# A change to a kernel

A Trainium2 kernel in raw Bass. Each change is traced through the code before it is run; then its result is given, and at the end why.

## The inputs

From the reference program:

~~~python
D_MODEL = 1024
BATCH = 1
SEQ = 256
DEPTH = 1
HEAD_DIM = 64
DSWA_PATTERNS = ((128, 1), (512, 4), (2048, 16))
DSWA_HEADS_PER_GROUP = 4
DSWA_GROUPS = len(DSWA_PATTERNS)
DSWA_HEADS = DSWA_GROUPS * DSWA_HEADS_PER_GROUP
FOX_HEADS = 8
ATTN_BLOCK = 128
NUM_BUCKETS = 32
MAX_DISTANCE = 2048
N_EXPERTS = 32
TOP_K = 4
D_FF_EXPERT = D_MODEL
SWIGLU_LIMIT = 7.0
SWIGLU_ALPHA = 1.702
EXPERT_BLOCK = 256
RMS_EPS = 1e-6
NEG_INF = -1e30
DSWA_WIDTH = DSWA_HEADS * HEAD_DIM
DSWA_OUT_WIDTH = DSWA_HEADS_PER_GROUP * HEAD_DIM
FOX_WIDTH = FOX_HEADS * HEAD_DIM
IN_PROJ_WIDTH = 3 * DSWA_WIDTH + 3 * FOX_WIDTH + FOX_HEADS + 2 * D_MODEL
kernel_name = "hybrid_dilated_fox_moe_layer"
_drawn_inputs = setup_inputs
def setup_inputs(seed: int = 0) -> dict:
    key = jax.random.key(seed)
    ks = jax.random.split(key, 20)
    f32 = jnp.float32
    nrm = lambda k, shape, s: jax.random.normal(k, shape, f32) * s
    return {
        "x": nrm(ks[0], (BATCH, SEQ, D_MODEL), 1.0),
        "ln1_g": 1.0 + nrm(ks[1], (DEPTH, D_MODEL), 0.02),
        "w_in": nrm(ks[2], (DEPTH, D_MODEL, IN_PROJ_WIDTH), D_MODEL ** -0.5),
        "b_forget": jnp.linspace(1.0, 6.0, FOX_HEADS, dtype=f32)[None, :] + nrm(ks[3], (DEPTH, FOX_HEADS), 0.1),
        "b_gate": nrm(ks[4], (DEPTH, 2 * D_MODEL), 0.1),
        "q_norm_a": 1.0 + nrm(ks[5], (DEPTH, HEAD_DIM), 0.02),
        "k_norm_a": 1.0 + nrm(ks[6], (DEPTH, HEAD_DIM), 0.02),
        "q_norm_b": 1.0 + nrm(ks[7], (DEPTH, HEAD_DIM), 0.02),
        "k_norm_b": 1.0 + nrm(ks[8], (DEPTH, HEAD_DIM), 0.02),
        "rel_bias": nrm(ks[9], (NUM_BUCKETS, DSWA_HEADS), 0.5),
        "w_branch_a": nrm(ks[10], (DEPTH, DSWA_OUT_WIDTH, D_MODEL), DSWA_OUT_WIDTH ** -0.5),
        "w_branch_b": nrm(ks[11], (DEPTH, FOX_WIDTH, D_MODEL), FOX_WIDTH ** -0.5),
        "w_out": nrm(ks[12], (DEPTH, D_MODEL, D_MODEL), D_MODEL ** -0.5),
        "ln2_g": 1.0 + nrm(ks[13], (DEPTH, D_MODEL), 0.02),
        "w_router": nrm(ks[14], (DEPTH, D_MODEL, N_EXPERTS), D_MODEL ** -0.5),
        "b_router": nrm(ks[15], (DEPTH, N_EXPERTS), 0.01),
        "w_gate_up": nrm(ks[16], (DEPTH, N_EXPERTS, D_MODEL, 2 * D_FF_EXPERT), D_MODEL ** -0.5),
        "b_gate_up": nrm(ks[17], (DEPTH, N_EXPERTS, 2 * D_FF_EXPERT), 0.01),
        "w_down": nrm(ks[18], (DEPTH, N_EXPERTS, D_FF_EXPERT, D_MODEL), D_FF_EXPERT ** -0.5),
        "b_down": nrm(ks[19], (DEPTH, N_EXPERTS, D_MODEL), 0.01),
    }
def setup_inputs(seed=0):
    import zlib
    import numpy as np
    out = dict(_drawn_inputs(seed))
    spreads = {}
    factors = {'ln1_g': 2.784,
     'b_gate': 2.881,
     'q_norm_a': 6.904,
     'k_norm_a': 4.896,
     'q_norm_b': 7.674,
     'k_norm_b': 3.592,
     'b_gate_up': 23.79,
     'b_down': 27.471,
     'ln2_g': 2.683,
     'b_router': 4.064}
    for name, (base, spread) in spreads.items():
        noise = np.random.default_rng([zlib.crc32(name.encode()), seed]).standard_normal(out[name].shape)
        drawn = base * np.exp(spread * noise) if base else spread * noise
        out[name] = __import__('jax').numpy.asarray(drawn.astype(out[name].dtype))
    for name, factor in factors.items():
        out[name] = (out[name] * factor).astype(out[name].dtype)
    return out
~~~

## The kernel

This version passes the check below. Parts that the changes do not touch are left out, as marked.

~~~python
from contextlib import ExitStack
import numpy as np
import concourse.bass as bass
from concourse import mybir
F32 = mybir.dt.float32
I32 = mybir.dt.int32
U32 = mybir.dt.uint32
ALU = mybir.AluOpType
ACT = mybir.ActivationFunctionType
AX_X = mybir.AxisListType.X
P = 128
D = 1024
SEQ = 256
TT = SEQ // P
KB = D // P
HD = 64
GROUPS, SLOTHEADS = 3, 4
AH = GROUPS * SLOTHEADS
AW = AH * HD
FH = 8
FW = FH * HD
EPS = 1e-6
NEG = -1e30
NB = 32
NE = 32
TOPK = 4
LIMIT, ALPHA = 7.0, 1.702
SLOTS = 64
MAXPASS = SEQ // SLOTS
BIG = 10000.0
RING = 6
SLOT = 4096
BANK = 512
QKW = 2 * AW + 2 * FW
VW = AW + FW
IN_CHUNKS = [
# ... lines 37 to 49 left out
NQK = 6
NIN = len(IN_CHUNKS)
NSMALL = 12
GATE0 = 8
QK_BATCHES = [(0, 4, 0), (4, 2, 0), (6, 4, 1), (10, 2, 1), (12, 4, 2), (16, 4, 3)]
FLIP_AT = 2
TOEP = 2 * P + P
PAIRS = ([("a", t, s) for t in range(TT) for s in (0, 2)]
         + [("b", t, s) for t in range(TT) for s in (0, 2, 4, 6)])
NPAIR = len(PAIRS)
NPA = 2 * TT
NU = 2 * NPAIR
NUA = 2 * NPA
def keys(p):
    return (PAIRS[p][1] + 1) * P
def width(p):
    return keys(p) * (GROUPS if PAIRS[p][0] == "a" else 1)
def blocks(p):
    kind, t, _ = PAIRS[p]
    return [(i, g, k) for i in range(2) for g in range(GROUPS if kind == "a" else 1) for k in range(t + 1)]
PIECES = [(p, blocks(p)[n:n + 4]) for p in range(NPAIR) for n in range(0, len(blocks(p)), 4)]
NGATE = TT * (NIN - GATE0)
def attention_order():
    order, filled = [], 0
    def fill(count):
        nonlocal filled
        for _ in range(min(count, NGATE * KB - filled)):
            order.append(("fill", filled))
            filled += 1
# ... lines 79 to 86 left out
        for i, (v, _) in enumerate(PIECES):
# ... lines 88 to 95 left out
ATTENTION = attention_order()
def build(nc, a, out):
    with ExitStack() as ctx:
        def sb(name, shape, dt=F32):
            return ctx.enter_context(nc.sbuf_tensor(name, shape, dt))
        def sem(name):
            return ctx.enter_context(nc.semaphore(name))
        ring = [sb(f"ring{i}", [P, SLOT]) for i in range(RING)]
        ps = [ctx.enter_context(nc.psum_tensor(f"ps{i}", [P, 2 * BANK], F32)) for i in range(4)]
        def bank(i):
            return ps[i // 2][:, (i % 2) * BANK:(i % 2 + 1) * BANK]
        xres = sb("xres", [P, TT, D])
        reg_n = sb("reg_n", [P, TT * D])
        reg_t = sb("reg_t", [P, KB * SEQ])
        reg_a = sb("reg_a", [P, TT * QKW])
        reg_b = sb("reg_b", [P, TT * QKW])
        vals = sb("vals", [P, TT, VW])
        gates = sb("gates", [P, TT, 2 * D])
        reg_r = sb("reg_r", [P, AH * SEQ])
        h = reg_n[:, :].rearrange("p (t d) -> p t d", t=TT)
        gate_bias = reg_n[:, :]
        merged = h
        xflat = xres[:, :, :].rearrange("p t d -> p (t d)")
# ... lines 119 to 121 left out
        hT = reg_t[:, :].rearrange("p (k s) -> p k s", k=KB)
        oT = reg_t[:, 0:6 * SEQ].rearrange("p (k s) -> p k s", k=6)
        qk = reg_a[:, :].rearrange("p (t d) -> p t d", t=TT)
        sq = reg_b[:, 2048:2048 + TT * BANK].rearrange("p (t d) -> p t d", t=TT)
        qkT = reg_b[:, :].rearrange("p (k s) -> p k s", k=QKW // P)
        mT = reg_b[:, 0:KB * SEQ].rearrange("p (k s) -> p k s", k=KB)
        bgu = reg_b[:, 2048:4096]
        bdown = reg_b[:, 4096:5120]
        toep = reg_r[:, :].rearrange("p (h c) -> p h c", h=AH)
        prod = reg_r[:, 0:2048].rearrange("p (i b c) -> p i b c", i=2, b=2)
        onehot = reg_b[0:NB, 0:TOEP]
        rmask = reg_b[0:AH, TOEP:2 * TOEP]
        rrow = reg_b[0:AH, 2 * TOEP:3 * TOEP]
        rel = reg_b[0:NB, 3 * TOEP:3 * TOEP + AH]
        vflat = vals[:, :, :].rearrange("p t d -> p (t d)")
# ... lines 137 to 139 left out
        GT = vflat[0:NE, 2 * hw:2 * hw + SEQ]
        logits, mask, G, posm = (vflat[:, 3 * hw + i * TT * NE:3 * hw + (i + 1) * TT * NE]
                                 .rearrange("p (t e) -> p t e", t=TT) for i in range(4))
        at = [0]
        def take(n):
            at[0] += n
            assert at[0] <= TT * QKW
            return reg_a[:, at[0] - n:at[0]]
        probs = [take(2 * GROUPS * SEQ).rearrange("p (i c) -> p i c", i=2) for _ in range(2)]
        probsT = [take(BANK) for _ in range(4)]
        at[0] = 0
        xT = take(KB * SLOTS).rearrange("p (k s) -> p k s", k=KB)
        glu_g, glu_u, glu_s, mid = [take(2 * P) for _ in range(4)]
        midT = take(4 * P).rearrange("p (j b s) -> p j b s", j=2, b=2)
        yb = take(BANK)
        pick = take(TT * SLOTS).rearrange("p (t s) -> p t s", t=TT)
        gpick = take(TT * P).rearrange("p (t s) -> p t s", t=TT)
        gpickT = take(TT * P)
        sel_e = take(SLOTS)
        cols = take(5)
        take(3)
        table = take(5 * (MAXPASS * NE + 1)).rearrange("p (e c) -> p e c", c=5)
        zeros = h[:, 0, 0:SEQ]
        ident = sb("ident", [P, P])
        anti = sb("anti", [P, P])
        ones = sb("ones", [P, P])
# ... lines 166 to 169 left out
        slot_no = sb("slot_no", [P, P])
# ... lines 171 to 198 left out
        cmax = sb("cmax", [P, 1])
        over = sb("over", [P, MAXPASS - 1])
        more = sb("more", [P, 1])
        counts = sb("counts", [P, 2], I32)
        scratch = nc.dram_tensor("rel_rows", [AH * TOEP], F32, kind="Internal")
        landed = [sem(f"landed{i}") for i in range(RING)]
        used = sem("used")
        x_in, g1_in, rel_op_in, small_in = sem("x_in"), sem("g1_in"), sem("rel_op_in"), sem("small_in")
        gbias_in, ebias_in, x2_in = sem("gbias_in"), sem("ebias_in"), sem("x2_in")
        consts = sem("consts")
        sq1, var1, std1, rstd1, h_ok, hT_ps, hT_ok = (sem(n) for n in (
# ... lines 210 to 220 left out
        oT_ps, oT_act, oT_dve, br_ps, br_mul, merged_ok = (sem(n) for n in (
            "oT_ps", "oT_act", "oT_dve", "br_ps", "br_mul", "merged_ok"))
        mT_ps, mT_ok, wo_ps, x1_ok = (sem(n) for n in ("mT_ps", "mT_ok", "wo_ps", "x1_ok"))
# ... lines 224 to 226 left out
            "lg_ps", "lg_ok", "tops", "topm", "gexp2", "rt", "mask_ok"))
        pos_ps, GT_ps, GT_ok, tab_ok, cnt_ok = (sem(n) for n in ("pos_ps", "GT_ps", "GT_ok", "tab_ok", "cnt_ok"))
        zero_ok = sem("zero_ok")
        col_ok, pick_ok, xg_ps, xg_ok, gp_ps, gp_ok = (sem(n) for n in (
            "col_ok", "pick_ok", "xg_ps", "xg_ok", "gp_ps", "gp_ok"))
        gu_ps, g_ok, sig_ok, u_ok, ug_ok, mid_ok, midT_ps, midT_ok = (sem(n) for n in (
            "gu_ps", "g_ok", "sig_ok", "u_ok", "ug_ok", "mid_ok", "midT_ps", "midT_ok"))
        dn_ps, yb_ok, scat = sem("dn_ps"), sem("yb_ok"), sem("scat")
        fin, stored = sem("fin"), sem("stored")
        n_pre = NIN + 4
        lands = [[16 * (i // RING + 1)] for i in range(n_pre)]
        extra = {NIN % RING: NIN}
        def landing(n):
            s = n % RING
            return 16 * (n // RING + 1) + (16 if s in extra and n >= extra[s] else 0)
        pre_land = [max([landing(n) for n in range(n_pre) if n % RING == s]) for s in range(RING)]
        PER = 6
        def eslot(c):
            return (n_pre + c) % RING
        w_in = a["w_in"][0]
        def expert_load(eng, e, c):
            slot = ring[eslot(c)]
            if c < 4:
                j, kh = c // 2, c % 2
                src = a["w_gate_up"][0][bass.ds(e, 1)].rearrange(
                    "o (p k) (w j c) -> p (o k) w j c", k=KB, w=2, j=2)[:, kh * 4:kh * 4 + 4, :, j, :]
                dst = slot[:, :].rearrange("p (k w c) -> p k w c", k=4, w=2)
                for w in range(2):
                    eng.dma_start(dst[:, :, w, :], src[:, :, w, :]).then_inc(landed[eslot(c)], 16)
            else:
                kh = c - 4
                src = a["w_down"][0][bass.ds(e, 1)].rearrange("o (k p) c -> p (o k) c", p=P)[:, kh * 4:kh * 4 + 4, :]
                eng.dma_start(slot[:, :].rearrange("p (k c) -> p k c", k=4), src).then_inc(landed[eslot(c)], 16)
        def eland(c):
            return 32 if c < 4 else 16
        block = ctx.enter_context(nc.Block())
        @block.sync
        def _(sp):
            for t in range(TT):
                sp.dma_start(xres[:, t, :], a["x"][0, t * P:(t + 1) * P, :]).then_inc(x_in, 16)
            for n, (c0, w, _) in enumerate(IN_CHUNKS):
                if n >= RING:
                    sp.wait_ge(proj, 2 * (n - RING + 1))
                sp.dma_start(ring[n % RING][:, 0:KB * w].rearrange("p (k c) -> p k c", k=KB),
                             w_in.rearrange("(p k) c -> p k c", k=KB)[:, :, c0:c0 + w]).then_inc(landed[n % RING], 16)
            def in_chunk_read(n):
                if n < GATE0:
                    sp.wait_ge(proj, 2 * (n + 1))
                else:
                    sp.wait_ge(gate_ps, TT * (n - GATE0 + 1))
            wbr = [(NIN, 0, a["w_branch_a"][0], 0, 2), (NIN, 2, a["w_branch_b"][0], 0, 2),
                   (NIN + 1, 0, a["w_branch_b"][0], 2, 2), (NIN + 2, 0, a["w_out"][0], 0, 4),
                   (NIN + 3, 0, a["w_out"][0], 4, 4)]
            for n, k0, w, b0, nb in wbr:
                in_chunk_read(n - RING)
                sp.dma_start(ring[n % RING][:, k0 * D:(k0 + nb) * D].rearrange("p (k c) -> p k c", k=nb),
                             w.rearrange("(k p) c -> p k c", p=P)[:, b0:b0 + nb, :]).then_inc(landed[n % RING], 16)
            for c in range(PER):
                if c < 2:
                    in_chunk_read(NIN - 2 + c)
                elif c < 4:
                    sp.wait_ge(br_ps, 2 * TT)
                else:
                    sp.wait_ge(wo_ps, 2 * TT)
                if c == 2:
                    sp.wait_ge(oT_ps, 2)
                    for t in range(TT):
                        sp.dma_start(xres[:, t, :], a["x"][0, t * P:(t + 1) * P, :]).then_inc(x2_in, 16)
                expert_load(sp, 0, c)
            def refill(t, e):
                for c in range(PER):
                    if c in (0, 2, 4):
                        sp.wait_ge(used, t * 3 + (c // 2 - 2))
                    elif c < 4:
                        sp.wait_ge(gu_ps, t * 2 + (c // 2 - 1))
                    else:
                        sp.wait_ge(dn_ps, t)
                    expert_load(sp, e, c)
            with sp.Fori(1, NE) as e:
                refill(e, e)
            sp.wait_ge(cnt_ok, 3)
            passes = sp.value_load(counts[0:1, 1:2], min_val=1, max_val=MAXPASS)
            with sp.If(passes > 1):
                with sp.Fori(1, passes) as q:
                    with sp.Fori(0, NE) as e:
                        refill(q * NE + e, e)
            for t in range(TT):
                sp.wait_ge(fin, t + 1)
                sp.dma_start(out[0, t * P:(t + 1) * P, :], xres[:, t, :]).then_inc(stored, 16)
            sp.wait_ge(stored, 16 * TT)
        @block.gpsimd
        def _(pool):
            pool.memset(ones[:, :], 1.0).then_inc(consts, 1)
            pool.memset(zeros, 0.0).then_inc(consts, 1)
            pool.wait_ge(consts, 2)
            pool.affine_select(out=ident[:, :], in_=zeros[:, 0:P], compare_op=ALU.not_equal, fill=1.0, base=0,
                               pattern=[[-1, P]], channel_multiplier=1).then_inc(consts, 1)
            pool.affine_select(out=tri_le[:, :], in_=ones[:, :], compare_op=ALU.is_ge, fill=0.0, base=0,
                               pattern=[[1, P]], channel_multiplier=-1).then_inc(consts, 1)
            pool.affine_select(out=tri_lt[:, :], in_=ones[:, :], compare_op=ALU.is_gt, fill=0.0, base=0,
                               pattern=[[1, P]], channel_multiplier=-1).then_inc(consts, 1)
            pool.affine_select(out=causal[:, :], in_=zeros, compare_op=ALU.is_ge, fill=NEG, base=P,
                               pattern=[[-1, SEQ]], channel_multiplier=1).then_inc(consts, 1)
            pool.iota(iota_i[:, :], pattern=[[0, 2], [1, SLOTS]], base=0, channel_multiplier=0).then_inc(consts, 1)
            pool.iota(exp_i[:, :], pattern=[[1, NE]], base=0, channel_multiplier=0).then_inc(consts, 1)
            pool.iota(thr_i[:, :], pattern=[[SLOTS, MAXPASS - 1]], base=SLOTS, channel_multiplier=0).then_inc(consts, 1)
            pool.wait_ge(consts, 9)
            pool.tensor_copy(slot_no[:, :], iota_i[:, :]).then_inc(consts, 1)
            pool.tensor_copy(exp_no[:, :], exp_i[:, :]).then_inc(consts, 1)
            pool.tensor_copy(thr[:, :], thr_i[:, :]).then_inc(consts, 1)
            pool.affine_select(out=anti[:, :], in_=zeros[:, 0:P], compare_op=ALU.not_equal, fill=1.0, base=1 - P,
                               pattern=[[1, P]], channel_multiplier=1).then_inc(consts, 1)
            for c in range(NQK):
                s0, w, _, d0 = [x for x in IN_CHUNKS[c][2] if x[2] == "qk"][0]
                for t in range(TT):
                    pool.wait_ge((ev_act, ev_dve)[t], c + 1)
                    if c:
                        pool.wait_ge(qsum, TT * c)
                    q = qk[:, t, d0:d0 + w]
                    pool.tensor_tensor(sq[:, t, 0:w], q, q, ALU.mult).then_inc(qsq, 1)
            pool.wait_ge(gbias_in, 16)
            for i in range(NGATE):
                pool.wait_ge(gate_raw, i + 1)
                o = (i // TT) * BANK
                g = gates[:, i % TT, o:o + BANK]
                pool.tensor_tensor(g, g, gate_bias[:, o:o + BANK], ALU.add).then_inc(gate_z, 1)
            pool.wait_ge(tab_ok, 1)
            pool.wait_ge(cnt_ok, 3)
            steps = pool.value_load(counts[0:1, 0:1], min_val=NE, max_val=MAXPASS * NE)
            def select(t, first):
                pool.tensor_copy(cols, table[:, bass.ds(t, 1), :].rearrange("p o c -> p (o c)")).then_inc(col_ok, 1)
                pool.wait_ge(col_ok, t + 1)
                if not first:
                    pool.wait_ge(xg_ps, t)
                    pool.wait_ge(gp_ps, t)
                    pool.wait_ge(gu_ps, 2 * t)
                pool.tensor_tensor(sel_e, ones[:, 0:SLOTS], cols[:, 4:5].to_broadcast([P, SLOTS]), ALU.mult)
                for tt in range(TT):
                    pool.tensor_scalar(pick[:, tt, :], slot_no[:, 0:SLOTS], cols[:, tt:tt + 1], None, ALU.is_equal)
                for tt in range(TT):
                    last = pool.tensor_scalar(gpick[:, tt, :], slot_no[:, :], cols[:, tt:tt + 1],
                                              cols[:, 2 + tt:3 + tt], ALU.is_equal, ALU.mult)
                last.then_inc(pick_ok, 1)
            select(0, True)
            with pool.Fori(0, steps) as t:
                pool.wait_ge(pick_ok, t + 1)
                select(t + 1, False)
        @block.scalar
        def _(act):
            act.dma_start(g1[:, :], a["ln1_g"][0].rearrange("(p k) -> p k", k=KB)).then_inc(g1_in, 16)
            for dst, src in ((rel, a["rel_bias"]), (onehot, a["bucket_onehot"]), (rmask, a["reach_mask"])):
                act.dma_start(dst, src).then_inc(rel_op_in, 16)
            small = [
                (fbias[:, :], a["b_forget"][0:1, :].to_broadcast([P, FH])),
# ... lines 381 to 460 left out
                               accum_out=esum[:, t:t + 1]).then_inc(gexp2, 1)
            act.wait_ge(GT_ps, 1)
            act.activation(GT, bank(5)[0:NE, 0:SEQ], ACT.Copy).then_inc(GT_ok, 1)
            act.wait_ge(cnt_ok, 3)
            steps = act.value_load(counts[0:1, 0:1], min_val=NE, max_val=MAXPASS * NE)
            act.wait_ge(gp_ps, 1)
            act.activation(gpickT, bank(7)[:, 0:TT * P], ACT.Copy).then_inc(gp_ok, 1)
            with act.Fori(0, steps) as t:
                for j in range(2):
                    act.wait_ge(g_ok, 2 * t + j + 1)
                    act.activation(glu_s, glu_g, ACT.Sigmoid, scale=ALPHA).then_inc(sig_ok, 1)
                for j in range(2):
                    act.wait_ge(midT_ps, 2 * t + j + 1)
                    act.activation(midT[:, j, :, :].rearrange("p b s -> p (b s)"), bank(7)[:, 0:2 * P],
                                   ACT.Copy).then_inc(midT_ok, 1)
                act.wait_ge(dn_ps, t + 1)
                act.activation(yb, bank(6), ACT.Copy).then_inc(yb_ok, 1)
                act.wait_ge(gp_ps, t + 2)
                act.wait_ge(scat, t + 1)
                act.activation(gpickT, bank(7)[:, 0:TT * P], ACT.Copy).then_inc(gp_ok, 1)
        @block.vector
        def _(dve):
            dve.memset(bdown[:, :], 0.0)
            dve.wait_ge(sq1, TT)
            dve.tensor_scalar(stat[:, 1, :], stat[:, 0, :], 1.0 / D, EPS, ALU.mult, ALU.add).then_inc(var1, 1)
            dve.wait_ge(std1, 1)
            dve.reciprocal(stat[:, 3, :], stat[:, 2, :]).then_inc(rstd1, 1)
# ... lines 488 to 666 left out
            dve.wait_ge(cnt_ok, 1)
            dve.tensor_scalar(over[:, :], thr[:, :], cmax[:, 0:1], None, ALU.is_lt).then_inc(rt, 1)
            dve.wait_ge(rt, 9)
            dve.tensor_reduce(more[:, :], over[:, :], AX_X, ALU.add).then_inc(rt, 1)
            dve.wait_ge(rt, 10)
            dve.tensor_scalar(counts[:, 0:1], more[:, :], float(NE), float(NE), ALU.mult, ALU.add).then_inc(cnt_ok, 1)
            dve.tensor_scalar(counts[:, 1:2], more[:, :], 1.0, None, ALU.add).then_inc(cnt_ok, 1)
            def gathered(t):
                dve.wait_ge(xg_ps, t + 1)
                dve.tensor_tensor(xT, bank(7).rearrange("p (k s) -> p k s", k=KB),
                                  g2[:, :].unsqueeze(2).to_broadcast([P, KB, SLOTS]), ALU.mult).then_inc(xg_ok, 1)
            dve.wait_ge(cnt_ok, 3)
            steps = dve.value_load(counts[0:1, 0:1], min_val=NE, max_val=MAXPASS * NE)
            gathered(0)
            with dve.Fori(0, steps) as t:
                for j in range(2):
                    dve.wait_ge(gu_ps, 2 * t + j + 1)
                    if j:
                        dve.wait_ge(mid_ok, 2 * t + 1)
# ... lines 686 to 693 left out
                    if j:
                        dve.wait_ge(midT_ps, 2 * t + 1)
                    dve.tensor_tensor(mid, glu_u, glu_s, ALU.mult).then_inc(mid_ok, 1)
                gathered(t + 1)
            dve.wait_ge(scat, steps)
            for t in range(TT):
                dve.tensor_tensor(xres[:, t, :], ps[t][:, :], xres[:, t, :], ALU.add).then_inc(fin, 1)
        @block.tensor
        def _(pe):
            dma_done = lambda n: pe.wait_ge(landed[n % RING], landing(n))
            pe.wait_ge(consts, 3)
            for i in range(4):
# ... lines 706 to 785 left out
            def turn(n):
                p, bs = PIECES[n]
                pe.wait_ge(pr_ok, 2 * p + 2)
                if n:
                    pe.wait_ge(pT_ok, n)
                for m, (i, g, k) in enumerate(bs):
                    o = g * keys(p) + k * P
                    last = pe.transpose(bank(4)[:, m * P:(m + 1) * P], probs[p % 2][:, i, o:o + P], ident[:, :])
                last.then_inc(pT_ps, 1)
# ... lines 795 to 848 left out
            for i in range(2 * TT):
                t, n = i // 2, i % 2
                pe.wait_ge(mT_ok, t + 1)
                for k in range(KB):
                    w = ring[(NIN + 2 + k // 4) % RING]
                    last = pe.matmul(bank(4 + i), mT[:, k, t * P:(t + 1) * P],
                                     w[:, (k % 4) * D + n * BANK:(k % 4) * D + (n + 1) * BANK],
                                     start=(k == 0), stop=(k == KB - 1))
                last.then_inc(wo_ps, 1)
            for i in range(4):
                t, half = i // 2, i % 2
# ... lines 860 to 886 left out
            def gather(t):
                pe.wait_ge(pick_ok, t + 1)
                for k in range(KB):
                    for tt in range(TT):
                        last = pe.matmul(bank(7)[:, k * SLOTS:(k + 1) * SLOTS],
                                         hn[:, tt, :].rearrange("p (q k) -> p k q", k=KB)[:, k, :], pick[:, tt, :],
                                         start=(tt == 0), stop=(tt == TT - 1))
                last.then_inc(xg_ps, 1)
            def turn_gates(t):
                pe.wait_ge(xg_ok, t + 1)
                for tt in range(TT):
                    last = pe.transpose(bank(7)[:, tt * P:(tt + 1) * P], gpick[:, tt, :], ident[:, :])
                last.then_inc(gp_ps, 1)
            def turn_mid(t, j):
                pe.wait_ge(mid_ok, 2 * t + j + 1)
                if j:
                    pe.wait_ge(midT_ok, 2 * t + 1)
                for b in range(2):
                    last = pe.transpose(bank(7)[:, b * P:(b + 1) * P], mid[:, b * P:(b + 1) * P], ident[:, :])
                last.then_inc(midT_ps, 1)
            def chunk(t, c):
                pe.wait_ge(landed[eslot(c)], t * eland(c) + (pre_land[eslot(c)] + eland(c)))
            def down(t, half):
                chunk(t, 4 + half)
                pe.wait_ge(midT_ok, 2 * t + half + 1)
                w = ring[eslot(4 + half)]
                for k in range(4):
                    for n in range(2):
                        last = pe.matmul(bank(6)[n * SLOTS:(n + 1) * SLOTS, :],
                                         midT[:, half, k % 2, (k // 2) * SLOTS:(k // 2 + 1) * SLOTS],
                                         w[:, k * D + n * BANK:k * D + (n + 1) * BANK],
                                         start=(half == 0 and k == 0), stop=(half == 1 and k == 3))
                last.then_inc((used, dn_ps)[half], 1)
            pe.wait_ge(cnt_ok, 3)
            steps = pe.value_load(counts[0:1, 0:1], min_val=NE, max_val=MAXPASS * NE)
            gather(0)
            turn_gates(0)
            with pe.Fori(0, steps) as t:
                pe.wait_ge(xg_ok, t + 1)
                for j in range(2):
                    gu = bank(4 + j)
                    for n in range(2):
                        pe.matmul(gu[n * SLOTS:(n + 1) * SLOTS, :], sel_e,
                                  bgu.rearrange("p (w j n c) -> p w j n c", w=2, j=2, n=2)[:, :, j, n, :],
                                  start=True, stop=False)
                    for kh in range(2):
                        chunk(t, 2 * j + kh)
                        w = ring[eslot(2 * j + kh)][:, :].rearrange("p (k w n c) -> p k w n c", k=4, w=2, n=2)
                        for k in range(4):
                            for n in range(2):
                                last = pe.matmul(gu[n * SLOTS:(n + 1) * SLOTS, :], xT[:, 4 * kh + k, :],
                                                 w[:, k, :, n, :], start=False, stop=(kh == 1 and k == 3))
                        if kh == 0:
                            last.then_inc(used, 1)
                    last.then_inc(gu_ps, 1)
                pe.wait_ge(gp_ok, t + 1)
                turn_mid(t, 0)
                down(t, 0)
                turn_mid(t, 1)
                down(t, 1)
                pe.wait_ge(midT_ok, 2 * t + 2)
                gather(t + 1)
                pe.wait_ge(yb_ok, t + 1)
                for tt in range(TT):
                    for n in range(2):
                        last = pe.matmul(bank(2 * tt + n), gpickT[n * SLOTS:(n + 1) * SLOTS, tt * P:(tt + 1) * P],
                                         yb[n * SLOTS:(n + 1) * SLOTS, :], start=False, stop=False,
                                         skip_group_check=True)
                last.then_inc(scat, 1)
                turn_gates(t + 1)
def _tables():
    max_exact, max_distance = NB // 2, 2048
    dist = 2 * P - 1 - np.arange(TOEP)
    n = np.maximum(dist, 0)
    large = max_exact + (np.log(np.maximum(n, 1).astype(np.float64) / max_exact) / np.log(max_distance / max_exact)
                         * (NB - max_exact)).astype(np.int64)
    bucket = np.where(n < max_exact, n, np.minimum(large, NB - 1))
    onehot = ((np.arange(NB)[:, None] == bucket[None, :]) & (dist >= 0)[None, :]).astype(np.float32)
    reach = np.zeros((AH, TOEP), np.float32)
    for g, (window, dilation) in enumerate(((128, 1), (512, 4), (2048, 16))):
        ok = (dist >= 0) & (dist % dilation == 0) & (dist <= window)
        reach[g * SLOTHEADS:(g + 1) * SLOTHEADS] = np.where(ok, 0.0, NEG)
    return onehot, reach
_INS = ["x", "ln1_g", "w_in", "b_forget", "b_gate", "q_norm_a", "k_norm_a", "q_norm_b", "k_norm_b", "rel_bias",
        "w_branch_a", "w_branch_b", "w_out", "ln2_g", "w_router", "b_router", "w_gate_up", "b_gate_up", "w_down",
        "b_down"]
def kernel(**inputs):
# ... lines 974 to 981 left out
    for name, v in given.items():
        arrays[f"in_{name}"] = v
        args[name] = nc.dram_tensor(f"in_{name}", v.shape, _mybir.dt.from_np(v.dtype), kind="ExternalInput").ap()
    out = nc.dram_tensor("out_0", (1, SEQ, D), F32, kind="ExternalOutput").ap()
# ... lines 986 to 989 left out
~~~

## The check

Each version is built for the chip and then run in the instruction-level simulator with its race detector on. The run must end, and the outputs must be finite and agree with the reference within bounds. A version can fail by a data race, a semaphore race, a deadlock, NaN or inf, wrong values, a read of memory that it has not written, or a refusal by the build. The simulator fills memory that was never written with NaN and refuses most reads of bytes that still belong to an earlier tile. The race detector takes semaphore waits and drains, with what follows from them, as order. Queue order serves between TensorE's matmuls and transposes, except in the row-tile case below; on another engine it does not order a compute instruction's write after an earlier compute instruction's read, whatever the distance. It also counts as data races, when nothing orders them, two engines on one PSUM bank and 32-partition quadrant, reads included; two matmuls from different row tiles of one tiling mode into one bank and quadrant; and two Pool instructions in which different Q7 cores both read or both write the same 16 partitions, the cores being counted from each operand's start partition. A wait on an engine's compute instruction covers its earlier compute instructions. Most reads of SBUF or PSUM bytes last written under another tensor's name are refused, padding included.

## Change 1, to the kernel above

~~~diff
--- before.py
+++ after.py
@@ -29,6 +29,7 @@
 MAXPASS = SEQ // SLOTS
 BIG = 10000.0
 RING = 6
+EXTRA = 3
 SLOT = 4096
 BANK = 512
 QKW = 2 * AW + 2 * FW
@@ -112,6 +113,8 @@
         vals = sb("vals", [P, TT, VW])
         gates = sb("gates", [P, TT, 2 * D])
         reg_r = sb("reg_r", [P, AH * SEQ])
+        slots = [r[:, :] for r in ring]
+        slots += [reg_b[:, 0:SLOT], gates[:, :, :].rearrange("p t d -> p (t d)"), reg_a[:, 0:SLOT]]
         h = reg_n[:, :].rearrange("p (t d) -> p t d", t=TT)
         gate_bias = reg_n[:, :]
         merged = h
@@ -124,11 +127,11 @@
         qk = reg_a[:, :].rearrange("p (t d) -> p t d", t=TT)
         sq = reg_b[:, 2048:2048 + TT * BANK].rearrange("p (t d) -> p t d", t=TT)
         qkT = reg_b[:, :].rearrange("p (k s) -> p k s", k=QKW // P)
-        mT = reg_b[:, 0:KB * SEQ].rearrange("p (k s) -> p k s", k=KB)
-        bgu = reg_b[:, 2048:4096]
-        bdown = reg_b[:, 4096:5120]
+        mT = hT
+        bgu = reg_r[:, 0:2 * D]
+        bdown = reg_r[:, 2 * D:3 * D]
         toep = reg_r[:, :].rearrange("p (h c) -> p h c", h=AH)
-        prod = reg_r[:, 0:2048].rearrange("p (i b c) -> p i b c", i=2, b=2)
+        prod = reg_a[:, 0:2048].rearrange("p (i b c) -> p i b c", i=2, b=2)
         onehot = reg_b[0:NB, 0:TOEP]
         rmask = reg_b[0:AH, TOEP:2 * TOEP]
         rrow = reg_b[0:AH, 2 * TOEP:3 * TOEP]
@@ -147,18 +150,16 @@
             return reg_a[:, at[0] - n:at[0]]
         probs = [take(2 * GROUPS * SEQ).rearrange("p (i c) -> p i c", i=2) for _ in range(2)]
         probsT = [take(BANK) for _ in range(4)]
-        at[0] = 0
-        xT = take(KB * SLOTS).rearrange("p (k s) -> p k s", k=KB)
-        glu_g, glu_u, glu_s, mid = [take(2 * P) for _ in range(4)]
-        midT = take(4 * P).rearrange("p (j b s) -> p j b s", j=2, b=2)
-        yb = take(BANK)
-        pick = take(TT * SLOTS).rearrange("p (t s) -> p t s", t=TT)
-        gpick = take(TT * P).rearrange("p (t s) -> p t s", t=TT)
-        gpickT = take(TT * P)
-        sel_e = take(SLOTS)
-        cols = take(5)
-        take(3)
-        table = take(5 * (MAXPASS * NE + 1)).rearrange("p (e c) -> p e c", c=5)
+        xT = reg_t[:, 0:KB * SLOTS].rearrange("p (k s) -> p k s", k=KB)
+        glu_g, glu_u, glu_s, mid = (reg_t[:, i * 2 * P:(i + 1) * 2 * P] for i in range(2, 6))
+        midT = reg_t[:, 12 * P:16 * P].rearrange("p (j b s) -> p j b s", j=2, b=2)
+        yb = vflat[:, 1024:1536]
+        gpick = vflat[:, 1536:1792].rearrange("p (t s) -> p t s", t=TT)
+        gpickT = vflat[:, 1792:2048]
+        pick = reg_b[:, SLOT:SLOT + TT * SLOTS].rearrange("p (t s) -> p t s", t=TT)
+        sel_e = reg_b[:, SLOT + 128:SLOT + 192]
+        cols = reg_b[:, SLOT + 192:SLOT + 197]
+        table = reg_b[:, SLOT + 200:SLOT + 200 + 5 * (MAXPASS * NE + 1)].rearrange("p (e c) -> p e c", c=5)
         zeros = h[:, 0, 0:SEQ]
         ident = sb("ident", [P, P])
         anti = sb("anti", [P, P])
@@ -199,10 +200,11 @@
         cmax = sb("cmax", [P, 1])
         over = sb("over", [P, MAXPASS - 1])
         more = sb("more", [P, 1])
-        counts = sb("counts", [P, 2], I32)
+        counts = sb("counts", [P, 3], I32)
         scratch = nc.dram_tensor("rel_rows", [AH * TOEP], F32, kind="Internal")
-        landed = [sem(f"landed{i}") for i in range(RING)]
+        landed = [sem(f"landed{i}") for i in range(RING + EXTRA)]
         used = sem("used")
+        sel_ok = sem("sel_ok")
         x_in, g1_in, rel_op_in, small_in = sem("x_in"), sem("g1_in"), sem("rel_op_in"), sem("small_in")
         gbias_in, ebias_in, x2_in = sem("gbias_in"), sem("ebias_in"), sem("x2_in")
         consts = sem("consts")
@@ -227,8 +229,8 @@
             "lg_ps", "lg_ok", "tops", "topm", "gexp2", "rt", "mask_ok"))
         pos_ps, GT_ps, GT_ok, tab_ok, cnt_ok = (sem(n) for n in ("pos_ps", "GT_ps", "GT_ok", "tab_ok", "cnt_ok"))
         zero_ok = sem("zero_ok")
-        col_ok, pick_ok, xg_ps, xg_ok, gp_ps, gp_ok = (sem(n) for n in (
-            "col_ok", "pick_ok", "xg_ps", "xg_ok", "gp_ps", "gp_ok"))
+        col_ok, pick_ok, gpick_ok, xg_ps, xg_ok, gp_ps, gp_ok = (sem(n) for n in (
+            "col_ok", "pick_ok", "gpick_ok", "xg_ps", "xg_ok", "gp_ps", "gp_ok"))
         gu_ps, g_ok, sig_ok, u_ok, ug_ok, mid_ok, midT_ps, midT_ok = (sem(n) for n in (
             "gu_ps", "g_ok", "sig_ok", "u_ok", "ug_ok", "mid_ok", "midT_ps", "midT_ok"))
         dn_ps, yb_ok, scat = sem("dn_ps"), sem("yb_ok"), sem("scat")
@@ -239,24 +241,24 @@
         def landing(n):
             s = n % RING
             return 16 * (n // RING + 1) + (16 if s in extra and n >= extra[s] else 0)
-        pre_land = [max([landing(n) for n in range(n_pre) if n % RING == s]) for s in range(RING)]
+        pre_land = [max([landing(n) for n in range(n_pre) if n % RING == s]) for s in range(RING)] + [0] * EXTRA
         PER = 6
-        def eslot(c):
-            return (n_pre + c) % RING
+        def eslot(c, odd):
+            return RING + c if odd and c < EXTRA else (n_pre + c) % RING
         w_in = a["w_in"][0]
-        def expert_load(eng, e, c):
-            slot = ring[eslot(c)]
+        def expert_load(eng, e, c, odd):
+            slot, done = slots[eslot(c, odd)], landed[eslot(c, odd)]
             if c < 4:
                 j, kh = c // 2, c % 2
                 src = a["w_gate_up"][0][bass.ds(e, 1)].rearrange(
                     "o (p k) (w j c) -> p (o k) w j c", k=KB, w=2, j=2)[:, kh * 4:kh * 4 + 4, :, j, :]
-                dst = slot[:, :].rearrange("p (k w c) -> p k w c", k=4, w=2)
+                dst = slot.rearrange("p (k w c) -> p k w c", k=4, w=2)
                 for w in range(2):
-                    eng.dma_start(dst[:, :, w, :], src[:, :, w, :]).then_inc(landed[eslot(c)], 16)
+                    eng.dma_start(dst[:, :, w, :], src[:, :, w, :]).then_inc(done, 16)
             else:
                 kh = c - 4
                 src = a["w_down"][0][bass.ds(e, 1)].rearrange("o (k p) c -> p (o k) c", p=P)[:, kh * 4:kh * 4 + 4, :]
-                eng.dma_start(slot[:, :].rearrange("p (k c) -> p k c", k=4), src).then_inc(landed[eslot(c)], 16)
+                eng.dma_start(slot.rearrange("p (k c) -> p k c", k=4), src).then_inc(done, 16)
         def eland(c):
             return 32 if c < 4 else 16
         block = ctx.enter_context(nc.Block())
@@ -281,39 +283,57 @@
                 in_chunk_read(n - RING)
                 sp.dma_start(ring[n % RING][:, k0 * D:(k0 + nb) * D].rearrange("p (k c) -> p k c", k=nb),
                              w.rearrange("(k p) c -> p k c", p=P)[:, b0:b0 + nb, :]).then_inc(landed[n % RING], 16)
-            for c in range(PER):
-                if c < 2:
-                    in_chunk_read(NIN - 2 + c)
-                elif c < 4:
-                    sp.wait_ge(br_ps, 2 * TT)
-                else:
-                    sp.wait_ge(wo_ps, 2 * TT)
-                if c == 2:
-                    sp.wait_ge(oT_ps, 2)
-                    for t in range(TT):
-                        sp.dma_start(xres[:, t, :], a["x"][0, t * P:(t + 1) * P, :]).then_inc(x2_in, 16)
-                expert_load(sp, 0, c)
-            def refill(t, e):
-                for c in range(PER):
-                    if c in (0, 2, 4):
-                        sp.wait_ge(used, t * 3 + (c // 2 - 2))
-                    elif c < 4:
-                        sp.wait_ge(gu_ps, t * 2 + (c // 2 - 1))
-                    else:
-                        sp.wait_ge(dn_ps, t)
-                    expert_load(sp, e, c)
-            with sp.Fori(1, NE) as e:
-                refill(e, e)
-            sp.wait_ge(cnt_ok, 3)
+            for c in range(2):
+                in_chunk_read(NIN - 2 + c)
+                expert_load(sp, 0, c, False)
+            sp.wait_ge(oT_ps, 2)
+            expert_load(sp, 1, 0, True)
+            for t in range(TT):
+                sp.dma_start(xres[:, t, :], a["x"][0, t * P:(t + 1) * P, :]).then_inc(x2_in, 16)
+            sp.wait_ge(br_ps, 2 * TT)
+            expert_load(sp, 0, 2, False)
+            expert_load(sp, 0, 3, False)
+            sp.wait_ge(merged_ok, 2 * TT)
+            expert_load(sp, 1, 1, True)
+            expert_load(sp, 1, 2, True)
+            sp.wait_ge(wo_ps, 2 * TT)
+            expert_load(sp, 0, 4, False)
+            expert_load(sp, 0, 5, False)
+            def load_first(t, e, odd):
+                sp.wait_ge(used, t * 3 - 5)
+                expert_load(sp, e, 0, odd)
+                sp.wait_ge(gu_ps, t * 2 - 3)
+                expert_load(sp, e, 1, odd)
+                sp.wait_ge(used, t * 3 - 4)
+                expert_load(sp, e, 2, odd)
+            def load_last(t, e):
+                sp.wait_ge(gu_ps, t * 2)
+                expert_load(sp, e, 3, False)
+                sp.wait_ge(used, t * 3)
+                expert_load(sp, e, 4, False)
+                sp.wait_ge(dn_ps, t)
+                expert_load(sp, e, 5, False)
+            with sp.Fori(0, (NE - 2) // 2) as i:
+                for u in range(2):
+                    load_first(i * 2 + (u + 2), i * 2 + (u + 2), u == 1)
+                    load_last(i * 2 + (u + 1), i * 2 + (u + 1))
+            load_last(NE - 1, NE - 1)
+            sp.wait_ge(cnt_ok, 4)
             passes = sp.value_load(counts[0:1, 1:2], min_val=1, max_val=MAXPASS)
             with sp.If(passes > 1):
                 with sp.Fori(1, passes) as q:
-                    with sp.Fori(0, NE) as e:
-                        refill(q * NE + e, e)
-            for t in range(TT):
-                sp.wait_ge(fin, t + 1)
-                sp.dma_start(out[0, t * P:(t + 1) * P, :], xres[:, t, :]).then_inc(stored, 16)
-            sp.wait_ge(stored, 16 * TT)
+                    load_first(q * NE, 0, False)
+                    load_first(q * NE + 1, 1, True)
+                    load_last(q * NE, 0)
+                    with sp.Fori(0, (NE - 2) // 2) as i:
+                        for u in range(2):
+                            load_first(q * NE + i * 2 + (u + 2), i * 2 + (u + 2), u == 1)
+                            load_last(q * NE + i * 2 + (u + 1), i * 2 + (u + 1))
+                    load_last(q * NE + (NE - 1), NE - 1)
+            for t in range(TT):
+                sp.wait_ge(fin, 2 * t + 1)
+                sp.dma_start(out[0, t * P:(t + 1) * P, 0:BANK], xres[:, t, 0:BANK]).then_inc(stored, 16)
+            sp.wait_ge(stored, 16 * 2 * TT)
         @block.gpsimd
         def _(pool):
             pool.memset(ones[:, :], 1.0).then_inc(consts, 1)
@@ -351,7 +371,7 @@
                 g = gates[:, i % TT, o:o + BANK]
                 pool.tensor_tensor(g, g, gate_bias[:, o:o + BANK], ALU.add).then_inc(gate_z, 1)
             pool.wait_ge(tab_ok, 1)
-            pool.wait_ge(cnt_ok, 3)
+            pool.wait_ge(cnt_ok, 4)
             steps = pool.value_load(counts[0:1, 0:1], min_val=NE, max_val=MAXPASS * NE)
             def select(t, first):
                 pool.tensor_copy(cols, table[:, bass.ds(t, 1), :].rearrange("p o c -> p (o c)")).then_inc(col_ok, 1)
@@ -359,17 +379,20 @@
                 if not first:
                     pool.wait_ge(xg_ps, t)
                     pool.wait_ge(gp_ps, t)
-                    pool.wait_ge(gu_ps, 2 * t)
-                pool.tensor_tensor(sel_e, ones[:, 0:SLOTS], cols[:, 4:5].to_broadcast([P, SLOTS]), ALU.mult)
-                for tt in range(TT):
-                    pool.tensor_scalar(pick[:, tt, :], slot_no[:, 0:SLOTS], cols[:, tt:tt + 1], None, ALU.is_equal)
+                pool.tensor_tensor(pick, slot_no[:, 0:SLOTS].unsqueeze(1).to_broadcast([P, TT, SLOTS]),
+                                   cols[:, 0:TT].unsqueeze(2).to_broadcast([P, TT, SLOTS]),
+                                   ALU.is_equal).then_inc(pick_ok, 1)
                 for tt in range(TT):
                     last = pool.tensor_scalar(gpick[:, tt, :], slot_no[:, :], cols[:, tt:tt + 1],
                                               cols[:, 2 + tt:3 + tt], ALU.is_equal, ALU.mult)
-                last.then_inc(pick_ok, 1)
+                last.then_inc(gpick_ok, 1)
+                if not first:
+                    pool.wait_ge(gu_ps, 2 * t)
+                pool.tensor_tensor(sel_e, ones[:, 0:SLOTS], cols[:, 4:5].to_broadcast([P, SLOTS]),
+                                   ALU.mult).then_inc(sel_ok, 1)
             select(0, True)
             with pool.Fori(0, steps) as t:
-                pool.wait_ge(pick_ok, t + 1)
+                pool.wait_ge(sel_ok, t + 1)
                 select(t + 1, False)
         @block.scalar
         def _(act):
@@ -461,7 +484,7 @@
                                accum_out=esum[:, t:t + 1]).then_inc(gexp2, 1)
             act.wait_ge(GT_ps, 1)
             act.activation(GT, bank(5)[0:NE, 0:SEQ], ACT.Copy).then_inc(GT_ok, 1)
-            act.wait_ge(cnt_ok, 3)
+            act.wait_ge(cnt_ok, 4)
             steps = act.value_load(counts[0:1, 0:1], min_val=NE, max_val=MAXPASS * NE)
             act.wait_ge(gp_ps, 1)
             act.activation(gpickT, bank(7)[:, 0:TT * P], ACT.Copy).then_inc(gp_ok, 1)
@@ -471,16 +494,18 @@
                     act.activation(glu_s, glu_g, ACT.Sigmoid, scale=ALPHA).then_inc(sig_ok, 1)
                 for j in range(2):
                     act.wait_ge(midT_ps, 2 * t + j + 1)
-                    act.activation(midT[:, j, :, :].rearrange("p b s -> p (b s)"), bank(7)[:, 0:2 * P],
+                    act.activation(midT[:, j, :, :].rearrange("p b s -> p (b s)"), bank(7)[:, 2 * j * P:2 * (j + 1) * P],
                                    ACT.Copy).then_inc(midT_ok, 1)
                 act.wait_ge(dn_ps, t + 1)
                 act.activation(yb, bank(6), ACT.Copy).then_inc(yb_ok, 1)
                 act.wait_ge(gp_ps, t + 2)
-                act.wait_ge(scat, t + 1)
+                act.wait_ge(scat, t * 4 + 4)
                 act.activation(gpickT, bank(7)[:, 0:TT * P], ACT.Copy).then_inc(gp_ok, 1)
+            for t in range(TT):
+                act.wait_ge(fin, 2 * t + 2)
+                act.dma_start(out[0, t * P:(t + 1) * P, BANK:D], xres[:, t, BANK:D]).then_inc(stored, 16)
         @block.vector
         def _(dve):
-            dve.memset(bdown[:, :], 0.0)
             dve.wait_ge(sq1, TT)
             dve.tensor_scalar(stat[:, 1, :], stat[:, 0, :], 1.0 / D, EPS, ALU.mult, ALU.add).then_inc(var1, 1)
             dve.wait_ge(std1, 1)
@@ -671,11 +696,12 @@
             dve.wait_ge(rt, 10)
             dve.tensor_scalar(counts[:, 0:1], more[:, :], float(NE), float(NE), ALU.mult, ALU.add).then_inc(cnt_ok, 1)
             dve.tensor_scalar(counts[:, 1:2], more[:, :], 1.0, None, ALU.add).then_inc(cnt_ok, 1)
+            dve.tensor_scalar(counts[:, 2:3], more[:, :], NE / 2, NE / 2, ALU.mult, ALU.add).then_inc(cnt_ok, 1)
             def gathered(t):
                 dve.wait_ge(xg_ps, t + 1)
-                dve.tensor_tensor(xT, bank(7).rearrange("p (k s) -> p k s", k=KB),
+                dve.tensor_tensor(xT, bank(4).rearrange("p (k s) -> p k s", k=KB),
                                   g2[:, :].unsqueeze(2).to_broadcast([P, KB, SLOTS]), ALU.mult).then_inc(xg_ok, 1)
-            dve.wait_ge(cnt_ok, 3)
+            dve.wait_ge(cnt_ok, 4)
             steps = dve.value_load(counts[0:1, 0:1], min_val=NE, max_val=MAXPASS * NE)
             gathered(0)
             with dve.Fori(0, steps) as t:
@@ -695,9 +721,11 @@
                         dve.wait_ge(midT_ps, 2 * t + 1)
                     dve.tensor_tensor(mid, glu_u, glu_s, ALU.mult).then_inc(mid_ok, 1)
                 gathered(t + 1)
-            dve.wait_ge(scat, steps)
-            for t in range(TT):
-                dve.tensor_tensor(xres[:, t, :], ps[t][:, :], xres[:, t, :], ALU.add).then_inc(fin, 1)
+            for i in range(2 * TT):
+                dve.wait_ge(scat, steps * 4 + (i - 3))
+                t, n = i // 2, i % 2
+                xs = xres[:, t, n * BANK:(n + 1) * BANK]
+                dve.tensor_tensor(xs, bank(i), xs, ALU.add).then_inc(fin, 1)
         @block.tensor
         def _(pe):
             dma_done = lambda n: pe.wait_ge(landed[n % RING], landing(n))
@@ -850,7 +878,7 @@
                 t, n = i // 2, i % 2
                 pe.wait_ge(mT_ok, t + 1)
                 for k in range(KB):
-                    w = ring[(NIN + 2 + k // 4) % RING]
+                    w = slots[(NIN + 2 + k // 4) % RING]
                     last = pe.matmul(bank(4 + i), mT[:, k, t * P:(t + 1) * P],
                                      w[:, (k % 4) * D + n * BANK:(k % 4) * D + (n + 1) * BANK],
                                      start=(k == 0), stop=(k == KB - 1))
@@ -888,28 +916,29 @@
                 pe.wait_ge(pick_ok, t + 1)
                 for k in range(KB):
                     for tt in range(TT):
-                        last = pe.matmul(bank(7)[:, k * SLOTS:(k + 1) * SLOTS],
+                        last = pe.matmul(bank(4)[:, k * SLOTS:(k + 1) * SLOTS],
                                          hn[:, tt, :].rearrange("p (q k) -> p k q", k=KB)[:, k, :], pick[:, tt, :],
                                          start=(tt == 0), stop=(tt == TT - 1))
                 last.then_inc(xg_ps, 1)
             def turn_gates(t):
-                pe.wait_ge(xg_ok, t + 1)
+                pe.wait_ge(gpick_ok, t + 1)
                 for tt in range(TT):
                     last = pe.transpose(bank(7)[:, tt * P:(tt + 1) * P], gpick[:, tt, :], ident[:, :])
                 last.then_inc(gp_ps, 1)
             def turn_mid(t, j):
-                pe.wait_ge(mid_ok, 2 * t + j + 1)
-                if j:
-                    pe.wait_ge(midT_ok, 2 * t + 1)
+                pe.wait_ge(mid_ok, t * 2 + (j + 1))
                 for b in range(2):
-                    last = pe.transpose(bank(7)[:, b * P:(b + 1) * P], mid[:, b * P:(b + 1) * P], ident[:, :])
+                    last = pe.transpose(bank(7)[:, (2 * j + b) * P:(2 * j + b + 1) * P], mid[:, b * P:(b + 1) * P],
+                                        ident[:, :])
                 last.then_inc(midT_ps, 1)
-            def chunk(t, c):
-                pe.wait_ge(landed[eslot(c)], t * eland(c) + (pre_land[eslot(c)] + eland(c)))
-            def down(t, half):
-                chunk(t, 4 + half)
-                pe.wait_ge(midT_ok, 2 * t + half + 1)
-                w = ring[eslot(4 + half)]
+            def chunk(i, u, c):
+                s = eslot(c, u == 1)
+                uses = i + 1 if c < EXTRA else i * 2 + (u + 1)
+                pe.wait_ge(landed[s], uses * eland(c) + pre_land[s])
+            def down(i, u, half):
+                chunk(i, u, 4 + half)
+                pe.wait_ge(midT_ok, i * 4 + (2 * u + half + 1))
+                w = slots[eslot(4 + half, u == 1)]
                 for k in range(4):
                     for n in range(2):
                         last = pe.matmul(bank(6)[n * SLOTS:(n + 1) * SLOTS, :],
@@ -917,43 +946,44 @@
                                          w[:, k * D + n * BANK:k * D + (n + 1) * BANK],
                                          start=(half == 0 and k == 0), stop=(half == 1 and k == 3))
                 last.then_inc((used, dn_ps)[half], 1)
-            pe.wait_ge(cnt_ok, 3)
-            steps = pe.value_load(counts[0:1, 0:1], min_val=NE, max_val=MAXPASS * NE)
+            pe.wait_ge(cnt_ok, 4)
+            pairs = pe.value_load(counts[0:1, 2:3], min_val=NE // 2, max_val=MAXPASS * NE // 2)
             gather(0)
             turn_gates(0)
-            with pe.Fori(0, steps) as t:
-                pe.wait_ge(xg_ok, t + 1)
-                for j in range(2):
-                    gu = bank(4 + j)
-                    for n in range(2):
-                        pe.matmul(gu[n * SLOTS:(n + 1) * SLOTS, :], sel_e,
-                                  bgu.rearrange("p (w j n c) -> p w j n c", w=2, j=2, n=2)[:, :, j, n, :],
-                                  start=True, stop=False)
-                    for kh in range(2):
-                        chunk(t, 2 * j + kh)
-                        w = ring[eslot(2 * j + kh)][:, :].rearrange("p (k w n c) -> p k w n c", k=4, w=2, n=2)
-                        for k in range(4):
-                            for n in range(2):
-                                last = pe.matmul(gu[n * SLOTS:(n + 1) * SLOTS, :], xT[:, 4 * kh + k, :],
-                                                 w[:, k, :, n, :], start=False, stop=(kh == 1 and k == 3))
-                        if kh == 0:
-                            last.then_inc(used, 1)
-                    last.then_inc(gu_ps, 1)
-                pe.wait_ge(gp_ok, t + 1)
-                turn_mid(t, 0)
-                down(t, 0)
-                turn_mid(t, 1)
-                down(t, 1)
-                pe.wait_ge(midT_ok, 2 * t + 2)
-                gather(t + 1)
-                pe.wait_ge(yb_ok, t + 1)
-                for tt in range(TT):
-                    for n in range(2):
-                        last = pe.matmul(bank(2 * tt + n), gpickT[n * SLOTS:(n + 1) * SLOTS, tt * P:(tt + 1) * P],
-                                         yb[n * SLOTS:(n + 1) * SLOTS, :], start=False, stop=False,
-                                         skip_group_check=True)
-                last.then_inc(scat, 1)
-                turn_gates(t + 1)
+            with pe.Fori(0, pairs) as i:
+                for u in range(2):
+                    t = i * 2 + u
+                    pe.wait_ge(xg_ok, t + 1)
+                    pe.wait_ge(sel_ok, t + 1)
+                    for j in range(2):
+                        gu = bank(4 + j)
+                        for n in range(2):
+                            pe.matmul(gu[n * SLOTS:(n + 1) * SLOTS, :], sel_e,
+                                      bgu.rearrange("p (w j n c) -> p w j n c", w=2, j=2, n=2)[:, :, j, n, :],
+                                      start=True, stop=False)
+                        for kh in range(2):
+                            chunk(i, u, 2 * j + kh)
+                            w = slots[eslot(2 * j + kh, u == 1)].rearrange("p (k w n c) -> p k w n c", k=4, w=2, n=2)
+                            for k in range(4):
+                                for n in range(2):
+                                    last = pe.matmul(gu[n * SLOTS:(n + 1) * SLOTS, :], xT[:, 4 * kh + k, :],
+                                                     w[:, k, :, n, :], start=False, stop=(kh == 1 and k == 3))
+                            if kh == 0:
+                                last.then_inc(used, 1)
+                        last.then_inc(gu_ps, 1)
+                    pe.wait_ge(gp_ok, t + 1)
+                    turn_mid(t, 0)
+                    gather(t + 1)
+                    turn_mid(t, 1)
+                    for half in range(2):
+                        down(i, u, half)
+                    turn_gates(t + 1)
+                    pe.wait_ge(yb_ok, t + 1)
+                    for tt in range(TT):
+                        for n in range(2):
+                            pe.matmul(bank(2 * tt + n), gpickT[n * SLOTS:(n + 1) * SLOTS, tt * P:(tt + 1) * P],
+                                      yb[n * SLOTS:(n + 1) * SLOTS, :], start=False, stop=False,
+                                      skip_group_check=True).then_inc(scat, 1)
 def _tables():
     max_exact, max_distance = NB // 2, 2048
     dist = 2 * P - 1 - np.arange(TOEP)
~~~

### Trace

1. Hunks in order.
   - `EXTRA`, `slots`: three more weight slots in `reg_b[0:4096]`, `gates`, `reg_a[0:4096]`.
   - `mT` moves to `reg_t`, `bgu`/`bdown` to `reg_r`, `prod` to `reg_a`.
   - Expert scratch moves to `reg_t`, `vflat` and `reg_b[4096:]`.
   - `counts` gains a column. `landed` becomes 9; `sel_ok` and `gpick_ok` are new.
   - `eslot`/`expert_load` take parity, and SP loading is rewritten.
   - Pool `select` is split into three signals.
   - ACT: `midT` copy reads bank 7 columns by j, `scat` counts 4 per step, half the output DMAs.
   - DVE: memset dropped, `gathered` reads bank 4, final add per bank.
   - PE: `gather` to bank 4, `turn_mid` to separate halves of bank 7 without its `midT_ok` wait, loop in pairs.

2. Bounds of the moved names.
   - `reg_r` has 12*256 = 3072 columns, and `bdown` ends at 3072.
   - In `reg_t` (2048), `xT` is 0:512, the four glu tiles 512:1536, `midT` 1536:2048.
   - In `reg_b` (5120), `pick` is 4096:4224, `sel_e` 4224:4288, `cols` 4288:4293, and `table` 4296 to 4296+645 = 4941. Slot 6 stops at 4096.
   - `vals` holds 2*1280 = 2560 columns, and `gpickT` ends at 2048. `hw` is left out, so the clearance from `logits` cannot be computed here. Nothing printed exceeds its tensor.

3. Does removing `dve.memset(bdown...)` leave unwritten bytes? The old region was also covered by `qkT`, 20 blocks of 256 columns. The new region lies in `reg_r`, covered by `toep`, twelve heads of 256 columns. `bgu` is read on all 128 partitions with `sel_e`; stale rows would hold finite `toep` data, multiplied by the one-hot zeros. The lines writing `toep` and loading the biases are left out.

4. SP counts. `used` rises three times per step and `gu_ps` twice.
   - `load_first(2)` waits `used >= 1`, `gu_ps >= 1`, `used >= 2`: exactly the ends of chunks 0, 1, 2 of step 0, two steps back in the same slot.
   - `load_last(1)` waits `gu_ps >= 2`, `used >= 3`, `dn_ps >= 1`: ends of chunks 3, 4, 5 of step 0.
   - A middle trip, i = 7, u = 1: `load_first(17)` waits `used >= 46`, which is 3*15+1.
   - The last is `load_last(31)`: `gu_ps >= 62`, `used >= 93`, `dn_ps >= 31`.
   On PE, chunks 0 to 2 expect `(i+1)*32 + pre_land[s]` and the others count every step. These agree with the loads, and pass two continues at t = 32 and 33.

5. First use of the extra slots. Slot 6 waits `oT_ps >= 2`, after attention has read `qkT`; slots 7 and 8 wait `merged_ok >= 2*TT`, after `gates` and `prod` are consumed. The producers of both semaphores are left out. Nothing printed uses those bytes later.

6. Pool. `select` overwrites `pick` after `xg_ps >= t`, `gpick` after `gp_ps >= t`, `sel_e` after `gu_ps >= 2t`. Before the next `cols` write, `sel_ok >= t+1` covers every earlier reader of `cols` on that engine. PE waits `pick_ok`, `gpick_ok` and `sel_ok` before their respective readers. Each old buffer has a matching release.

7. Bank 4 is now shared by `gu` for j = 0 and by `gather(t+1)`. Does the gather overwrite it under DVE? `turn_mid(t, 0)` precedes it and waits `mid_ok >= 2t+1`; DVE's j = 0 product follows its reads of bank 4, and the wait covers earlier instructions. The next step's first matmul waits `xg_ok >= t+2`, after `gathered(t+1)` has read bank 4. Closed on both sides.

8. Bank 7, step t = 0. `turn_mid(0,0)` writes columns 0:256 and raises `midT_ps` to 1. ACT then runs `act.activation(midT[:, 0...], bank(7)[:, 0:256])` and raises `midT_ok` to 1. PE goes on to `gather(1)` in bank 4, then `turn_mid(0,1)`, writing columns 256:512 of the same bank across all 128 partitions. Is that write after ACT's read? The only printed wait in `turn_mid(0, 1)` is `mid_ok >= 2`; the old `if j: pe.wait_ge(midT_ok, 2 * t + 1)` is gone. Disjoint columns do not help: the Trainium skill's PSUM page puts the hazard at bank and 32-partition quadrant, even for disjoint columns.

9. Could `mid_ok >= 2` imply the read by another path? DVE's j = 1 product waits `midT_ps >= 1`, which is PE's own transpose and not ACT's copy. Its `glu_s` input requires `sig_ok >= 2`, but ACT issues both Sigmoids before the first `midT` copy, so that precedes the read. `gather(1)` waits `pick_ok >= 2`, which Pool gives after `xg_ps >= 1`, `gp_ps >= 1` and its own `col_ok`; none comes from ACT's copy. DVE lines 686 to 693 are partly left out, but the hunks change nothing there, and the printed `midT_ps` wait is what frees `mid`. No printed line supplies `midT_ok >= 1` before the second transpose; its first appearance on PE is in `down(i, u, 0)`, after both transposes.

10. A middle trip, t = 17: the ACT read gives `midT_ok = 35`, PE's `turn_mid` waits only `mid_ok >= 36`. The last, t = 31: 63 against `mid_ok >= 64`. The pattern repeats every step. In the other direction ACT's second copy does wait `midT_ps >= 2t+2`. `turn_gates(t+1)` follows `down` half 1, hence `midT_ok >= 2t+2`, and is safe.

11. Remaining places.
    - `scat` rises four per step, and ACT waits 4t+4 before rewriting `gpickT`.
    - DVE's final wait, `steps*4 + (i-3)`, names exactly the last write to bank i.
    - `stored` reaches 4*16 = 64, all waited for.
    - `yb_ok` is waited for by PE before the next `down` overwrites bank 6.
    - No cycle appears: `gather(t+1)` depends on Pool work released by step t's earlier signals.

12. Weighing: slot counts, bounds and the bank 4 reuse hold on the printed lines. The removed `midT_ok` wait leaves ACT reading bank 7 while PE may write it in the same quadrants, unordered on every step from the first. The forecast is a data race reported as a PSUM bank conflict, with the left-out DVE lines the only remaining doubt.

Verdict before the run: it fails with a data race (chance of passing: 6 in 100).

### Result

The version was refused by the build.

~~~text
AssertionError: tensor_tensor on nc.gpsimd: is_equal with in0 dt.float32, in1 dt.float32 and out dt.float32 has no Pool-engine datapath: with a floating-point out the Pool engine runs only pow, or add, subtract and mult on floating-point inputs (neuron-cc: NCC_IBIR766 "the Pool engine only supports pow/add/subtract/mult for float TensorTensor", or NCC_IXCG966 / NCC_IXCG083 when in0 is a 32- or 64-bit integer); use nc.vector.tensor_tensor
  line 1016, in kernel: build(nc, args, out)
  line 337, in build: @block.gpsimd
  line 393, in _: select(0, True)
  line 382, in select: pool.tensor_tensor(pick, slot_no[:, 0:SLOTS].unsqueeze(1).to_broadcast([P, TT, SLOTS]),
~~~

## Trying a fix

The build refuses `tensor_tensor` on `nc.gpsimd` with `is_equal`, two float32 inputs and float32 out: with a floating-point output, Pool runs only pow, or add, subtract and mult. Line 382, reached from `select(0, True)` at line 393, is the call the change added to fill `pick` for both `tt`. The other Pool `tensor_tensor` calls printed use `ALU.mult` or `ALU.add`. A repair must fill both halves in a permitted form and raise `pick_ok` once; the removed `tensor_scalar` pair does so and keeps the compare on Pool, whose waits already guard `pick`. The refusal stopped the build before anything ran, so it hides steps 8 to 10: the dropped `midT_ok` wait leaves PE writing bank 7 beside ACT's read. That wait alone is restored too.

~~~diff
--- before.py
+++ after.py
@@ -380,7 +380,7 @@
                     pool.wait_ge(xg_ps, t)
                     pool.wait_ge(gp_ps, t)
-                pool.tensor_tensor(pick, slot_no[:, 0:SLOTS].unsqueeze(1).to_broadcast([P, TT, SLOTS]),
-                                   cols[:, 0:TT].unsqueeze(2).to_broadcast([P, TT, SLOTS]),
-                                   ALU.is_equal).then_inc(pick_ok, 1)
+                for tt in range(TT):
+                    last = pool.tensor_scalar(pick[:, tt, :], slot_no[:, 0:SLOTS], cols[:, tt:tt + 1], None, ALU.is_equal)
+                last.then_inc(pick_ok, 1)
                 for tt in range(TT):
                     last = pool.tensor_scalar(gpick[:, tt, :], slot_no[:, :], cols[:, tt:tt + 1],
@@ -928,4 +928,6 @@
             def turn_mid(t, j):
                 pe.wait_ge(mid_ok, t * 2 + (j + 1))
+                if j:
+                    pe.wait_ge(midT_ok, t * 2 + 1)
                 for b in range(2):
                     last = pe.transpose(bank(7)[:, (2 * j + b) * P:(2 * j + b + 1) * P], mid[:, b * P:(b + 1) * P],
~~~

The `tensor_scalar` form built before, and `pick_ok` still rises once per `select`, after both halves. The restored wait puts ACT's first `midT` copy before PE's second transpose. It adds no cycle: that copy needs both Sigmoids and `midT_ps >= 2t+1`, none of which needs the second transpose. Left-out users of the moved regions, and the earlier reload of `xres` after `oT_ps >= 2`, remain the main risk; a pass is more likely than not. Chance of passing: 73 in 100.

The patched version ran through, but was refused by a rule of the check.

~~~text
negative_wait: it waits on a semaphore against a negative constant, or a register that may be negative, for which a chip waits for ever: leave such a wait out: ['DVE_tmp_1277', 'DVE_tmp_1281', 'DVE_tmp_1285']
~~~

### A second try, on top of the first

The build refusal is gone and the run went through; the rule refused waits that the first fault had hidden. The message names three `DVE_tmp` registers. The DVE tail is likely their source: `steps * 4 + (i - 3)` subtracts 3, 2 and 1 for `i` = 0, 1, 2, and nothing for `i` = 3. With `min_val=NE`, the smallest target is 4*32-3 = 125, but the rule apparently does not carry that bound to the three sums. SP's `t * 3 - 5` becomes `i * 6 + 1` or `i * 6 + 4` in the first pass and starts from `q` = 1 later; no SP register is named. A repair must drop the subtraction. Waiting for `steps * 4` everywhere would do, but would lose the wait per bank, so each bank gets its own `scat` semaphore, raised once per step, and DVE waits for `steps`.

~~~diff
--- before.py
+++ after.py
@@ -234,5 +234,5 @@
         gu_ps, g_ok, sig_ok, u_ok, ug_ok, mid_ok, midT_ps, midT_ok = (sem(n) for n in (
             "gu_ps", "g_ok", "sig_ok", "u_ok", "ug_ok", "mid_ok", "midT_ps", "midT_ok"))
-        dn_ps, yb_ok, scat = sem("dn_ps"), sem("yb_ok"), sem("scat")
+        dn_ps, yb_ok, scat = sem("dn_ps"), sem("yb_ok"), [sem(f"scat{i}") for i in range(2 * TT)]
         fin, stored = sem("fin"), sem("stored")
         n_pre = NIN + 4
@@ -500,5 +500,5 @@
                 act.activation(yb, bank(6), ACT.Copy).then_inc(yb_ok, 1)
                 act.wait_ge(gp_ps, t + 2)
-                act.wait_ge(scat, t * 4 + 4)
+                act.wait_ge(scat[2 * TT - 1], t + 1)
                 act.activation(gpickT, bank(7)[:, 0:TT * P], ACT.Copy).then_inc(gp_ok, 1)
             for t in range(TT):
@@ -723,5 +723,5 @@
                 gathered(t + 1)
             for i in range(2 * TT):
-                dve.wait_ge(scat, steps * 4 + (i - 3))
+                dve.wait_ge(scat[i], steps)
                 t, n = i // 2, i % 2
                 xs = xres[:, t, n * BANK:(n + 1) * BANK]
@@ -986,5 +986,5 @@
                             pe.matmul(bank(2 * tt + n), gpickT[n * SLOTS:(n + 1) * SLOTS, tt * P:(tt + 1) * P],
                                       yb[n * SLOTS:(n + 1) * SLOTS, :], start=False, stop=False,
-                                      skip_group_check=True).then_inc(scat, 1)
+                                      skip_group_check=True).then_inc(scat[2 * tt + n], 1)
 def _tables():
     max_exact, max_distance = NB // 2, 2048
~~~

Each of the four semaphores reaches `steps` at its bank's last scatter, so DVE's read still follows the final write and no target is a difference. ACT waits for the fourth, whose matmul covers the three before it, before rewriting `gpickT`. The risks are three more semaphores and a left-out use of `scat`, both unlikely to matter. The previous run reached its end, so a pass is likely unless the rule meant other DVE waits. Chance of passing: 90 in 100.

The patched version passed the check.

The pass confirms the edits together; a chip did not run the patched version. The first try cures the build refusal, with no order beyond the restored bank 7 wait. The second only quiets the rule on waits: by the printed bounds the three targets were never below 125, 126 and 127, and the new waits order the same instructions. It gives up the fused `pick` instruction and the overlap of ACT's first `midT` copy with PE's second transpose; that wait was not tested alone. Deadlock freedom and the uses of `scat` rested partly on left-out lines. The source of the three registers was inferred.

## Why change 1 failed

The message supplies the deciding rule: Pool's datapath for a floating-point `tensor_tensor` has no comparison. Before the change, `tensor_scalar` kept `is_equal` outside it, `if j: pe.wait_ge(midT_ok, 2 * t + 1)` kept PE off bank 7, and `dve.wait_ge(scat, steps)` subtracted nothing. The second run adds a rule: a wait target may be neither a negative constant nor a register that may be negative. By the printed bounds these sums stay positive.

The trace in hindsight. Step 6 was incomplete rather than false. It treated the rewritten `select` only as releases and waits ("Each old buffer has a matching release") and never asked whether the new instruction is legal on Pool. Step 1 had already reduced the hunk to "split into three signals", losing the switch from `tensor_scalar` to `tensor_tensor` with `ALU.is_equal`.

The conflict of steps 8 to 10 was never run: the build stopped first, and both tries included the `midT_ok` wait. The printed lines support it as a likely real second fault, with DVE lines 686 to 693 left out.

Step 11 holds in its arithmetic for DVE's final wait, `steps*4 + (i-3)`, but did not ask whether the check accepts the form of the target. Step 12 was false in forecasting a data race as the reported failure and in calling the left-out DVE lines the only remaining doubt: it never weighed a build refusal or a rule of the check.

To carry over. When a change moves a Pool operation to another instruction form, as from `tensor_scalar` to `tensor_tensor` here, check the operation and the input and output dtypes against what Pool accepts in that form before tracing any ordering. Check too that no wait target is a negative constant or a register that the check may take for negative; a difference from a loaded value deserves a look even where its bounds keep it positive.
